# A change to a kernel

A Trainium2 kernel in raw Bass. Each change is traced through the code before it is run; then its result is given, and at the end why.

## The inputs

From the reference program:

~~~python
D_MODEL = 1024
BATCH = 1
SEQ = 128
DEPTH = 1
DEC_BATCH = 1
DEC_SEQ = 256
PAST_LEN = 128
GRID_W = 64
N_HEADS = 8
HEAD_DIM = 64
V_DIM = 2 * HEAD_DIM
AXIS_DIM = HEAD_DIM // 2
ROPE_THETA = 10000.0
N_FOURIER_GROUPS = 4
FOURIER_GROUP = D_MODEL // N_FOURIER_GROUPS
D_FF = 2816
N_EXPERTS = 8
TOP_K = 2
Q_BLOCK = 128
EPS = 1e-6
SUBLN_EPS = 1e-5
N_MOD = 6
LAMBDA_INIT_0 = 0.8 - 0.6 * math.exp(-0.3 * 0)
kernel_name = "hybrid_diffattn_fnet_prefix_diffusion_step"
F32 = jnp.float32
_drawn_inputs = setup_inputs
def setup_inputs(seed: int = 0) -> dict:
    key = jax.random.key(seed)
    ks = iter(jax.random.split(key, 40))
    nrm = lambda shape, s: jax.random.normal(next(ks), shape, F32) * s
    gain = lambda n: 1.0 + 0.02 * jax.random.normal(next(ks), (n,), F32)
    d = D_MODEL
    inv_d = d ** -0.5
    return {
        "x_prompt": nrm((BATCH, SEQ, d), 1.0),
        "x_sample": nrm((DEC_BATCH, DEC_SEQ, d), 1.0),
        "c": nrm((DEC_BATCH, d), 1.0),
        "cache_k_0": nrm((DEC_BATCH, PAST_LEN, N_HEADS, 2 * HEAD_DIM), 1.0),
        "cache_v_0": nrm((DEC_BATCH, PAST_LEN, N_HEADS, V_DIM), 1.0),
        "c_ctx": nrm((d,), 1.0),
        "ada_w_0": nrm((d, N_MOD * d), 0.5 * inv_d),
        "ada_b_0": nrm((N_MOD * d,), 0.02),
        "norm1_g_0": gain(d),
        "norm2_g_0": gain(d),
        "w_qkv_0": nrm((d, 3 * N_HEADS * 2 * HEAD_DIM), inv_d),
        "lambda_q1_0": nrm((HEAD_DIM,), 0.1),
        "lambda_k1_0": nrm((HEAD_DIM,), 0.1),
        "lambda_q2_0": nrm((HEAD_DIM,), 0.1),
        "lambda_k2_0": nrm((HEAD_DIM,), 0.1),
        "subln_g_0": gain(V_DIM),
        "w_o_0": nrm((N_HEADS * V_DIM, d), inv_d),
        "w_gu_0": nrm((d, 2 * D_FF), inv_d),
        "w_down_0": nrm((D_FF, d), D_FF ** -0.5),
        "ada_w_1": nrm((d, N_MOD * d), 0.5 * inv_d),
        "ada_b_1": nrm((N_MOD * d,), 0.02),
        "norm1_g_1": gain(d),
        "norm2_g_1": gain(d),
        "w_fourier_1": nrm((d, d), inv_d),
        "w_router_1": nrm((d, N_EXPERTS), inv_d),
        "w_gu_e_1": nrm((N_EXPERTS, d, 2 * D_FF), inv_d),
        "w_down_e_1": nrm((N_EXPERTS, D_FF, d), D_FF ** -0.5),
        "final_norm_g": gain(d),
    }
def setup_inputs(seed=0):
    import zlib
    import numpy as np
    out = dict(_drawn_inputs(seed))
    spreads = {}
    factors = {'norm1_g_0': 3.117,
     'norm2_g_0': 5.082,
     'lambda_k1_0': 3.571,
     'lambda_q2_0': 3.299,
     'lambda_k2_0': 4.447,
     'subln_g_0': 8.0,
     'norm1_g_1': 52.994,
     'norm2_g_1': 8.987,
     'final_norm_g': 9.599,
     'cache_k_0': 8.0,
     'cache_v_0': 8.0}
    for name, (base, spread) in spreads.items():
        noise = np.random.default_rng([zlib.crc32(name.encode()), seed]).standard_normal(out[name].shape)
        drawn = base * np.exp(spread * noise) if base else spread * noise
        out[name] = __import__('jax').numpy.asarray(drawn.astype(out[name].dtype))
    for name, factor in factors.items():
        out[name] = (out[name] * factor).astype(out[name].dtype)
    return out
~~~

## The kernel

This version passes the check below. Parts that the changes do not touch are left out, as marked.

~~~python
from contextlib import ExitStack
import numpy as np
import concourse.bass as bass
from concourse import mybir
F32 = mybir.dt.float32
F32R = mybir.dt.float32r
I32 = mybir.dt.int32
U32 = mybir.dt.uint32
ALU = mybir.AluOpType
ACT = mybir.ActivationFunctionType
AX = mybir.AxisListType
P = 128
D = 1024
KC = D // P
TILES = 3
TOK = TILES * P
# ... lines 17 to 19 left out
HD = 64
# ... lines 21 to 27 left out
HALF = 512
UNIT = 2048
RAW = 6
RING = 3
# ... lines 32 to 44 left out
def ada_at(item):
    if not 0 <= item < ITEMS or item % TILES:
        return []
    first = 2 * (item // TILES)
    return [(2 + m // KC, m % KC) for m in range(first, first + 2)]
def ada_complete(item):
    before = ada_at(item - 1)
# ... lines 52 to 68 left out
STREAM = stream_before_experts()
SPLIT_AT = [u for u, it in enumerate(STREAM) if it[0] != "ada"]
ADA_AT = [u for u, it in enumerate(STREAM) if it[0] == "ada"]
# ... lines 72 to 75 left out
MOE_U0 = len(STREAM)
EXTRA = (2 * TOK) // (P + 1)
CHUNKS = ((0, 1024), (1024, 1024), (2048, 768))
NC = len(CHUNKS)
# ... lines 80 to 84 left out
def moe_units():
    def gu(e, c):
# ... lines 87 to 103 left out
def build(nc, t):
    with ExitStack() as ctx:
        def sb(name, shape, dt=F32, stack=ctx):
            return stack.enter_context(nc.sbuf_tensor(name, shape, dt))
        def sem(name):
            return ctx.enter_context(nc.semaphore(name))
        ps = ctx.enter_context(nc.psum_tensor("ps", [P, 8, HALF], F32))
        raw = sb("raw", [P, RAW, UNIT])
# ... lines 112 to 115 left out
        gates = sb("gates", [P, HALF])
        lane = sb("lane", [P, 6])
        gbc = sb("gbc", [P, 2, D])
        ident = sb("ident", [P, P])
        iota = sb("iota", [P, P])
# ... lines 121 to 128 left out
        modv = sb("modv", [P, 6, 2, KC, 2])
        mod_a = sb("mod_a", [P, 4, KC, 2])
        sub_g = sb("sub_g", [P, 1])
        lamv = sb("lamv", [P, 4, HD])
        lams = sb("lams", [P, 4])
# ... lines 134 to 139 stand in the diff
        mhalf = sb("mhalf", [P, 24])
        o_ssq = sb("o_ssq", [P, TILES, HEADS])
        o_msq = sb("o_msq", [P, TILES, HEADS])
        o_rstd = sb("o_rstd", [P, TILES, HEADS])
        nmx = sb("nmx", [P, 2, 2])
# ... lines 145 to 183 left out
        def over(stack_fn):
            with ExitStack() as s:
                return stack_fn(s)
        def phase_h(s):
            return (sb("h_hi", [P, KC, TOK], F32R, s), sb("h_lo", [P, KC, TOK], F32R, s))
# ... lines 189 to 192 left out
        h_hi, h_lo = over(phase_h)
        qT, kT, prob, amap, aT = over(phase_attn)
        def dense(s):
            sb("skip_h", [P, 2, KC, TOK], F32, s)
            h32 = sb("h32", [P, KC, TOK], F32, s)
            xn = sb("xn", [P, TILES, D], F32, s)
            dft_ch = sb("dft_ch", [P, 2, HALF], F32, s)
            dft_p = sb("dft_p", [P, 2, P], F32, s)
            dft_s = sb("dft_s", [P, 2, 2, 256], F32, s)
            with ExitStack() as q:
                v = sb("v", [P, TILES, D], F32, q)
                cos = sb("cos", [P, 2, HD], F32, q)
                sin = sb("sin", [P, 2, HD], F32, q)
                rope_a = sb("rope_a", [P, HALF], F32, q)
                rope_b = sb("rope_b", [P, HALF], F32, q)
            with ExitStack() as q:
                ff_hi = sb("ff_hi", [P, 2, 2, TOK], F32R, q)
# ... lines 210 to 220 stand in the diff
        zeros = over(zero_tile)
        def first_or_last(s):
            with ExitStack() as q:
                rows = sb("rows", [P, TILES, D], F32, q)
            with ExitStack() as q:
                acc = sb("acc", [P, TILES, D], F32, q)
            sb("rows_space", [P, TILES, D], F32, s)
            return rows, acc
        def rows_or_last(s):
            with ExitStack() as q:
                pair = (sb("xg", [P, D], F32, q), sb("y_rows", [P, D], F32, q))
# ... lines 232 to 252 left out
        def experts(s):
            return (first_or_last(s), rows_or_last(s), sb("et", [P, D], F32, s),
                    sb("ring_hi_more", [P, UNIT], F32R, s), sb("ring_lo_more", [P, UNIT], F32R, s),
                    one_or_other(s),
                    sb("eh", [P, D], F32, s), parts_or_choice(s),
                    sb("sel", [P, 2, TILES, P], F32, s), sb("selx", [P, TILES, P], F32, s),
                    sb("selT", [P, TOK], F32R, s))
        ((rows, acc), (xg, y_rows, y_hi, y_lo, sel_y), et, ring_hi_more, ring_lo_more, (xe, (x_tok, x_hT, x_y)),
         eh, (eh_hi, eh_lo, sel_h), sel, selx, selT) = over(experts)
        choice = [sel[:, 0], sel[:, 1], sel_y[:, 0], sel_y[:, 1], sel_h[:, 0], sel_h[:, 1], sel_h[:, 2], selx[:]]
        ehi = [ring_hi[:, i, :] for i in range(RING)] + [ring_hi_more[:]]
        elo = [ring_lo[:, i, :] for i in range(RING)] + [ring_lo_more[:]]
        rows_dram = nc.dram_tensor("rows_dram", (TOK, D), F32, kind="Internal").ap()
        acc_dram = nc.dram_tensor("acc_dram", (TOK + P, D), F32, kind="Internal").ap()
        kbuf = h32[:].rearrange("p k m -> p (k m)").rearrange("p (t n) -> p t n", t=TILES)
# ... lines 268 to 274 stand in the diff
        x_loaded, cvecs_loaded, ident_loaded, lam_loaded = map(sem, ("x_loaded", "cvecs_loaded", "ident_loaded", "lam_loaded"))
        rope_loaded, cache_loaded, dft_loaded, route_loaded, final_g_loaded = map(
# ... lines 277 to 282 stand in the diff
        mrow_ready, modT_ps, modv_ready, mod_a_ready = map(
            sem, ("mrow_ready", "modT_ps", "modv_ready", "mod_a_ready"))
        ssq_ready, msq_ready, rstd_ready, xn_ready, xT_ps, h32_ready, h32_upper, hhi_ready, hlo_ready, x_upd = map(
            sem, ("ssq_ready", "msq_ready", "rstd_ready", "xn_ready", "xT_ps", "h32_ready", "h32_upper", "hhi_ready", "hlo_ready", "x_upd"))
        qkv_acc, qkv_sb, rope_done, ctx_stored = map(sem, ("qkv_acc", "qkv_sb", "rope_done", "ctx_stored"))
        qkT_ps, qT_sb, kT_sb, score_ps, negmax, exp_done, a_ready, aT_ps, aT_sb, o_ps, o_sb = map(
            sem, ("qkT_ps", "qT_sb", "kT_sb", "score_ps", "negmax", "exp_done", "a_ready", "aT_ps", "aT_sb", "o_ps", "o_sb"))
        o_ep, o_sum, o_ms, o_rs, on_ready = map(sem, ("o_ep", "o_sum", "o_ms", "o_rs", "on_ready"))
# ... lines 291 to 298 stand in the diff
            sem, ("tokT_ps", "rows_ready", "rows_stored", "zero_ready", "acc_zeroed"))
        sel_ready, idx_ps, idx_first, idx_ready, selT_ps, selT_sb, xg_loaded, xe_ps, xe_hi_ready, xe_lo_ready = map(
            sem, ("sel_ready", "idx_ps", "idx_first", "idx_ready", "selT_ps", "selT_sb", "xg_loaded", "xe_ps",
                  "xe_hi_ready", "xe_lo_ready"))
        et_ready, ea_ready, eh_ready, ehT_ps, eh_hi_ready, eh_lo_ready = map(
            sem, ("et_ready", "ea_ready", "eh_ready", "ehT_ps", "eh_hi_ready", "eh_lo_ready"))
        y_sb, y_sent, acc_loaded, ey_hi_ready, ey_lo_ready, comb_ps, comb_sb, y_ready, y_stored, cnt_ready, xch = map(
            sem, ("y_sb", "y_sent", "acc_loaded", "ey_hi_ready", "ey_lo_ready", "comb_ps", "comb_sb", "y_ready",
                  "y_stored", "cnt_ready", "xch"))
        meta_ready, x_sel, x_selT_ps, x_tok_ps, x_selT_sb, x_tok_sb, x_used = map(
            sem, ("meta_ready", "x_sel", "x_selT_ps", "x_tok_ps", "x_selT_sb", "x_tok_sb", "x_used"))
        x_idx_ps, x_idx_sb, x_rows_loaded = map(sem, ("x_idx_ps", "x_idx_sb", "x_rows_loaded"))
        x_tanh, x_h_half, x_h, x_hT_ps, x_hT_sb, x_y_sb, x_comb_ps, x_comb_sb = map(
            sem, ("x_tanh", "x_h_half", "x_h", "x_hT_ps", "x_hT_sb", "x_y_sb", "x_comb_ps", "x_comb_sb"))
        x_loaded_w = [sem(f"x_loaded_w{i}") for i in range(RING)]
        block = ctx.enter_context(nc.Block())
# ... lines 315 to 321 stand in the diff
            return w.rearrange("(k p) (u n) -> p k u n", p=P, u=2)[:, kh * 4:kh * 4 + 4, :, c * 256:c * 256 + 256]
        def down_source(w, c):
            return w.rearrange("(s p) n -> p s n", p=P)[:, 2 * c:2 * c + 2, :]
        def slot_view(slot, kind):
            s = raw[:, slot, :]
            if kind == "gu":
# ... lines 328 to 330 left out
            if kind == "ada":
# ... lines 332 to 334 left out
            return MOE0 + last_of(kind, e, c) + 1
        def moe_source(m):
            kind, e, c, n = MU[m]
            if kind == "gu":
                at, w = CHUNKS[c]
# ... lines 340 to 347 stand in the diff
                dst = slot_view(slot, kind)
                if kind == "ada":
                    src = ada_rows[a // 3][:, b, (a % 3) * UNIT:(a % 3 + 1) * UNIT]
                elif kind == "gu":
# ... lines 352 to 357 stand in the diff
                    for g in range(2):
# ... lines 359 to 374 stand in the diff
                    sp.dma_start(x[:, 1:3, :], t["x_sample"].rearrange("b (t p) n -> (b p) t n", p=P)).then_inc(x_loaded, 16)
# ... lines 376 to 382 stand in the diff
                if MU[m][0] == "gu":
                    dst = dst.rearrange("p (u n) -> p u n", u=2)
                sp.dma_start(dst, moe_source(m)).then_inc(raw_loaded[slot], 16)
            sp.wait_ge(meta_ready, 1)
            blocks = sp.value_load(meta[0:1, EXTRA:EXTRA + 1], min_val=0, max_val=EXTRA)
            sp.wait_ge(lo_ready, MOE0 + NM)
            with sp.If(blocks > 0):
                with sp.Fori(0, EXTRA) as b:
                    e = sp.value_load(meta[0:1, bass.ds(b, 1)], min_val=0, max_val=N_EXP - 1)
                    for m, (kind, c, kh) in enumerate(FFN_UNITS):
                        if m < RING:
                            sp.wait_ge(x_sel, b + 1)
                        else:
                            sp.wait_ge(x_used, NU * b + m - RING + 1)
                        load(m % RING, kind, c, kh, (t["w_gu_e_1"][e], t["w_down_e_1"][e]), x_loaded_w)
            sp.end_ifs()
            sp.wait_ge(ctx_stored, 32)
            sp.wait_ge(y_stored, 48)
        x_unit_loaded, x_slot_total = [], [0] * RING
        for m in range(NU):
            x_slot_total[m % RING] += 32 if FFN_UNITS[m][0] == "gu" else 16
            x_unit_loaded.append(x_slot_total[m % RING])
# ... lines 405 to 411 stand in the diff
            per_slot[(MOE_U0 + m) % RAW] += 16
# ... lines 413 to 418 stand in the diff
        def _(pool):
            def load_bias(g):
                b = t[f"ada_b_{g // 3}"]
                for j in range(4):
                    src = b[(g % 3) * UNIT + j * HALF:(g % 3) * UNIT + (j + 1) * HALF]
                    pool.dma_start(mrow[32 * j:32 * j + 32, g % 2, :],
                                   src.partition_broadcast(32)).then_inc(bias_loaded[g], 16)
# ... lines 426 to 431 left out
            def link(ins):
                chain[0] += 1
                ins.then_inc(xch, 1)
                pool.wait_ge(xch, chain[0])
            def total(out, a):
                lead = (slice(None),) * (len(a.shape) - 1)
                for w in (4, 2, 1):
                    lower, upper = a[lead + (slice(0, w),)], a[lead + (slice(w, 2 * w),)]
                    dst = lower if w > 1 else (out.unsqueeze(2) if len(a.shape) == 3 else out)
# ... lines 441 to 470 left out
            def norm_pool(n):
                for k in range(TILES):
                    pool.wait_ge(ssq_ready, 3 * n + k + 1)
                    pool.tensor_scalar(msq[:, n, k:k + 1], ssq[:, n, k:k + 1], 1.0 / D, EPS,
                                       ALU.mult, ALU.add).then_inc(msq_ready, 1)
# ... lines 476 to 481 left out
            for c, name in enumerate(("rope_cos", "rope_sin")):
                pool.dma_start((cos, sin)[c][:], t[name].rearrange("(t p) n -> p t n", p=P)).then_inc(rope_loaded, 16)
# ... lines 484 to 486 left out
            pool.dma_start(dft_ch[:], t["dft_ch"].rearrange("(k p) n -> p k n", p=P)).then_inc(dft_loaded, 16)
            pool.dma_start(dft_p[:], t["dft_p"].rearrange("p (k n) -> p k n", k=2)).then_inc(dft_loaded, 16)
            pool.dma_start(dft_s[:], t["dft_s"].rearrange("(k p) (c n) -> p k c n", p=P, c=2)).then_inc(dft_loaded, 16)
            pool.dma_start(iota[:], t["iota"]).then_inc(route_loaded, 16)
            pool.dma_start(tri[:], t["tri"]).then_inc(route_loaded, 16)
            pool.dma_start(wr[:], t["w_router_1"].rearrange("(k p) n -> p k n", p=P)).then_inc(route_loaded, 16)
# ... lines 493 to 498 left out
            for i in range(ITEMS):
# ... lines 500 to 509 left out
                pool.tensor_scalar(o_msq[:, k, h:h + 1], o_ssq[:, k, h:h + 1], 1.0 / P, o_eps[:, k, h:h + 1],
                                   ALU.mult, ALU.add).then_inc(o_ms, 1)
                pool.wait_ge(o_ms, i + 1)
                pool.tensor_tensor(o_rstd[:, k, h:h + 1], o_msq[:, k, h:h + 1], mhalf[:, 0:1],
                                   ALU.pow).then_inc(o_rs, 1)
                pool.wait_ge(o_rs, i + 1)
                rows = obuf[:, k, h * P:(h + 1) * P]
# ... lines 517 to 522 stand in the diff
            pool.wait_ge(zero_ready, 1)
# ... lines 524 to 529 stand in the diff
            def bring_rows(e):
                if e:
                    pool.wait_ge(xe_ps, 2 * e)
                pool.indirect_dma_start(xg[:], None, rows_dram, bass.IndirectOffsetOnAxis(ap=pick_to[:, e:e + 1], axis=0)
                                        ).then_inc(xg_loaded, 16)
            def send_rows(e):
# ... lines 536 to 538 left out
                pool.indirect_dma_start(acc_dram, bass.IndirectOffsetOnAxis(ap=send_to[:, e:e + 1], axis=0), y_rows[:],
                                        None, compute_op=ALU.add).then_inc(y_sent, 16)
# ... lines 541 to 552 left out
            pool.dma_start(acc[:], acc_dram[0:TOK, :].rearrange("(t p) n -> p t n", p=P)).then_inc(acc_loaded, 16)
# ... lines 554 to 564 left out
        def _(act):
            act.dma_start(ident[:], t["ident"]).then_inc(ident_loaded, 16)
            row = 0
            for name, n in (("norm1_g_0", 8), ("norm2_g_0", 8), ("norm1_g_1", 8), ("norm2_g_1", 8), ("subln_g_0", 1)):
                act.dma_start(gvecs[row:row + n, :], t[name].rearrange("(k p) -> k p", p=P)).then_inc(gvecs_loaded, 16)
# ... lines 570 to 628 left out
            for s in range(len(QKV_UNITS) + 1):
                if s + 2 < len(QKV_UNITS):
                    split_hi(QKV0 + s + 2)
                if s and QKV_UNITS[s - 1][2] == 1:
                    n = QKV_UNITS[s - 1][1]
                    dst = (qbuf, kbuf, v)[n // 2]
# ... lines 635 to 671 left out
            for k in range(TILES):
                act.wait_ge(xT_ps, 3 + k + 1)
# ... lines 674 to 686 left out
            for s in range(NU + 1):
                if s and FFN_UNITS[s - 1][0] == "gu" and FFN_UNITS[s - 1][2] == 1:
# ... lines 689 to 692 left out
                    for j in range(2):
                        act.activation(tnh[:, j, :], ps[:, 2 * j, 0:TOK], ACT.Tanh, scale=0.5).then_inc(tanh_ready, 1)
                    if c >= 2:
                        act.wait_ge(unit_used, FFN0 + FFN_UNITS.index(("down", c - 2, 0)) + 1)
                    for j in range(2):
                        act.wait_ge(ffh_ready, 2 * c + j + 1)
                        act.activation(ff_hi[:, c % 2, j, :], hb[:, j, :], ACT.Copy).then_inc(ffhi_ready, 1)
                if s + 2 < NU:
                    split_hi(FFN0 + s + 2)
                if 3 <= s < 7:
# ... lines 703 to 719 stand in the diff
            split_hi(WF0 + 3)
            def hi(m):
                wait_moe_loaded(act, m)
                w = width(m)
                act.wait_ge(unit_used, MOE0 + max(0, m - RINGM + 1))
                act.activation(ehi[m % RINGM][:, 0:w], raw[:, (MOE_U0 + m) % RAW, 0:w], ACT.Copy).then_inc(hi_ready, 1)
# ... lines 726 to 733 left out
            for k in range(TILES):
                act.wait_ge(tokT_ps, 2 * k + 2)
                act.activation(rows[:, k, :].rearrange("p (a n) -> p a n", a=2), ps[:, 2 * k:2 * k + 2, :],
                               ACT.Copy).then_inc(rows_ready, 1)
# ... lines 738 to 742 left out
            def high_xe(e, half, bank):
                act.wait_ge(xe_ps, 2 * e + half + 1)
                act.activation(xe[:, e % 2, 0, 4 * half:4 * half + 4, :],
                               ps[:, bank, :].rearrange("p (k n) -> p k n", k=4), ACT.Copy).then_inc(xe_hi_ready, 1)
            def high_eh(e, c):
                if NC * e + c:
                    act.wait_ge(unit_used, used_by("down", *((e, c - 1) if c else (e - 1, NC - 1))))
                for half in range(2):
                    n = min(4, CHUNKS[c][1] // P - 4 * half)
                    act.wait_ge(ehT_ps, 2 * (NC * e + c) + half + 1)
                    act.activation(eh_hi[:, 4 * half:4 * half + n, :],
                                   ps[:, 6 + half, 0:n * P].rearrange("p (s n) -> p s n", s=n),
                                   ACT.Copy).then_inc(eh_hi_ready, 1)
            def tanh_gate(e, c):
                w = CHUNKS[c][1]
                act.wait_ge(unit_used, used_by("gu", e, c))
# ... lines 759 to 835 left out
        def _(dve):
            chain = [0]
            def link(ins):
                chain[0] += 1
                ins.then_inc(vch, 1)
                dve.wait_ge(vch, chain[0])
# ... lines 842 to 865 left out
            def ada_rows_out(g):
                dve.wait_ge(ada_used, KC * (g + 1))
                dve.wait_ge(bias_loaded[g], 64)
                dve.tensor_tensor(mrow[:, g % 2, :], ps[:, 7, :], mrow[:, g % 2, :], ALU.add).then_inc(mrow_ready, 1)
                if g in GATE_GROUPS:
                    n = GATE_GROUPS.index(g)
                    dve.wait_ge(mrow_ready, g + 1)
                    if n == 0:
                        dve.wait_ge(lane_loaded, 16)
                        ins = dve.tensor_scalar(gates[:], mrow[:, g % 2, :], lane[:, g:g + 1], None, ALU.mult)
                    else:
                        dve.wait_ge(gates_ready, n)
                        ins = dve.scalar_tensor_tensor(gates[:], mrow[:, g % 2, :], lane[:, g:g + 1], gates[:],
                                                       ALU.mult, ALU.add)
                    ins.then_inc(gates_ready, 1)
            def ada_cols_out(g):
                dve.wait_ge(modT_ps, g + 1)
                src = ps[:, 7, :].rearrange("p (q j r) -> p q j r", q=4, j=4)
                for c in range(2):
                    ins = dve.tensor_copy(
                        modv[:, g, :, :, c].rearrange("p v (h q) -> p (v h) q", h=2).rearrange("p j q -> p q j"),
                        src[:, :, :, c])
                ins.then_inc(modv_ready, 1)
# ... lines 889 to 900 left out
            def norm_dve(n, turned, split, meanwhile=None):
                gs, vs, gc, vc, row = NORMS[n]
# ... lines 903 to 909 left out
                for k in range(TILES):
                    dve.wait_ge(xT_ps, 3 * turned + k + 1)
# ... lines 912 to 916 left out
                    ins.then_inc(h32_ready, 1)
# ... lines 918 to 928 left out
            def rope(n):
                buf = (qbuf, kbuf)[n // 2]
                for k in (1, 2):
# ... lines 932 to 936 left out
                    table = lambda a: a[:, k - 1, :].unsqueeze(1).to_broadcast([P, 8, HD])
                    dve.tensor_tensor(g8(rope_a[:]), g8(xs), table(cos), ALU.mult)
                    halves = lambda a: a.rearrange("p g (a f r) -> p g a f r", a=2, f=2)
                    for f in range(2):
                        for a in range(2):
                            ins = dve.tensor_tensor(halves(g8(rope_b[:]))[:, :, a, f, :], halves(g8(xs))[:, :, a, 1 - f, :],
                                                    halves(table(sin))[:, :, a, f, :], ALU.mult)
# ... lines 944 to 955 stand in the diff
            def queries_turned(h):
                dve.wait_ge(qkT_ps, h + 1)
                if h >= 2:
                    dve.wait_ge(score_ps, 3 * (h - 1))
                dve.tensor_scalar(qT[:, h % 2, :], ps[:, 5, 0:TOK], SCALE, None, ALU.mult).then_inc(qT_sb, 1)
                dve.tensor_copy(kT[:, h % 2, :], ps[:, 6, :]).then_inc(kT_sb, 1)
            def row_max(i):
                n = P if i % 3 == 0 else TOK
# ... lines 964 to 966 left out
            def difference(i):
# ... lines 968 to 974 left out
                dve.scalar_tensor_tensor(amap[:, i % 2, 0:n], prob[:, i % 2, 1, 0:n], l1[:, i % 2:i % 2 + 1],
                                         prob[:, i % 2, 0, 0:n], ALU.mult, ALU.add).then_inc(a_ready, 1)
            def out_rows(i):
                h, k = i // 3, i % 3
                dve.wait_ge(o_ps, i + 1)
                dve.tensor_copy(obuf[:, k, h * P:(h + 1) * P], ps[:, 5, TOK:HALF]).then_inc(o_sb, 1)
# ... lines 981 to 1000 left out
            for k in range(TILES):
                dve.wait_ge(hhi_ready, 3 + k + 1)
                for q in range(2):
                    part = (slice(None), slice(4 * q, 4 * q + 4), slice(k * P, (k + 1) * P))
# ... lines 1005 to 1007 left out
            def add_projection(w, n, first):
                for k in range(TILES):
# ... lines 1010 to 1015 left out
                    cols = slice(n * HALF, (n + 1) * HALF)
# ... lines 1017 to 1031 left out
            def add_y(c, n):
# ... lines 1033 to 1035 left out
                else:
                    dve.wait_ge(unit_used, FFN0 + FFN_UNITS.index(("down", c, 0)) + 1)
                dst = yacc[:, k, half * HALF:(half + 1) * HALF]
                if c == 0:
                    dve.tensor_copy(dst, ps[:, 4 + n % 3, :]).then_inc(y_added, 1)
                else:
                    dve.wait_ge(y_added, 6 * (c - 1) + n + 1)
                    dve.tensor_tensor(dst, ps[:, 4 + n % 3, :], dst, ALU.add).then_inc(y_added, 1)
            for s in range(NU + 1):
# ... lines 1045 to 1064 left out
                if s == 0:
                    ada_rows_out(4)
            def add_gated(buf, n):
                k, cols = n // 2, slice((n % 2) * HALF, (n % 2 + 1) * HALF)
                link(dve.tensor_tensor(buf[:, k, cols], buf[:, k, cols], gbc[:, COND[k], cols], ALU.mult))
                dve.tensor_tensor(x[:, k, cols], x[:, k, cols], buf[:, k, cols], ALU.add).then_inc(x_upd, 1)
            dve.wait_ge(gbc_sb, 8)
            for n in range(6):
                add_y(FFC - 1, n)
# ... lines 1074 to 1093 stand in the diff
            norm_dve(3, 4, None)
            def lo(m):
                w = width(m)
                dve.wait_ge(hi_ready, MOE0 + m + 1)
                dve.tensor_tensor(elo[m % RINGM][:, 0:w], raw[:, (MOE_U0 + m) % RAW, 0:w],
                                  ehi[m % RINGM][:, 0:w].bitcast(F32), ALU.subtract).then_inc(lo_ready, 1)
            dve.wait_ge(route_loaded, 48)
            dve.wait_ge(ident_loaded, 16)
            link(dve.tensor_tensor_reduce(o_junk[:], ident[:], iota[:], 1.0, 0.0, ALU.mult, ALU.add, pidx[:]))
            for k in range(TILES):
                dve.tensor_scalar(vals[:, k, :, 0], pidx[:].to_broadcast([P, N_EXP]), float(P * k + 1), None, ALU.add)
# ... lines 1105 to 1124 left out
            dve.tensor_tensor(mask[:], oh1[:], oh2[:], ALU.add).then_inc(mask_ready, 1)
# ... lines 1126 to 1181 left out
            def fold(n):
                k, cols = n // 2, slice((n % 2) * HALF, (n % 2 + 1) * HALF)
# ... lines 1184 to 1215 left out
            def add_to_x(n, count, added):
                k, half = n // 2, n % 2
                cols = slice(half * HALF, (half + 1) * HALF)
# ... lines 1219 to 1259 left out
        def _(pe):
# ... lines 1261 to 1264 left out
            def ada_unit(g, k):
                n = KC * g + k
                u = ADA_AT[n]
                wait_loaded(pe, u)
                if k == 0 and g:
                    pe.wait_ge(modv_ready, g)
                if k == 0 and g >= 4:
                    pe.wait_ge(gbc_sb, 4 * (g - 3))
                for j in range(4):
                    ins = pe.matmul(ps[32 * j:32 * j + 32, 7, :], cond[:, k, :],
                                    raw[:, u % RAW, j * HALF:(j + 1) * HALF], start=(k == 0), stop=(k == KC - 1))
                ins.then_inc(ada_used, 1)
# ... lines 1277 to 1302 left out
            def spread_gate(q, j, bank=7):
                layer, second = q // 2, q % 2
                g = 3 * layer + 1 + second
                pe.wait_ge(gates_ready, (2, 3, 4, 4)[q])
                if bank == 7 and j:
                    pe.wait_ge(gbc_sb, 4 * q + j)
                elif bank == 7 and q < 3:
                    pe.wait_ge(modv_ready, 4 + q)
                elif bank == 7:
                    pe.wait_ge(gbc_sb, 4 * q)
                c, half = j // 2, j % 2
                row = 32 * (2 * second + half) + 2 * g + c
                pe.matmul(ps[:, bank, :], ident[:, row:row + 1].to_broadcast([P, P]), gates[:],
                          start=True, stop=True).then_inc(gbc_ps, 1)
            turn_normed(0)
            ada_turn(0)
            def project(first, n, kh, s, banks, acc_sem, acc_base, hsem, hbase, after_tile=None):
                pe.wait_ge(lo_ready, first + s + 1)
                slot = (first + s) % RING
                for k in range(TILES):
                    if hsem is not None:
                        pe.wait_ge(hsem, hbase + k + 1)
                    for q in range(4):
                        kc = kh * 4 + q
                        cols = slice(k * P, (k + 1) * P)
# ... lines 1328 to 1343 left out
            def turn_heads(h):
# ... lines 1345 to 1353 left out
                cols = slice(h * P, (h + 1) * P)
# ... lines 1355 to 1377 left out
            def values(i):
                h, k = i // 3, i % 3
                cols = slice(h * P, (h + 1) * P)
# ... lines 1381 to 1407 left out
            def projection(first, w, hsem, hbase, after_tile):
                for s in range(4):
                    n, kh = s // 2, s % 2
# ... lines 1411 to 1428 left out
            for s, (kind, c, kh) in enumerate(FFN_UNITS):
                if s == 0:
                    continue
                pe.wait_ge(lo_ready, FFN0 + s + 1)
                slot = (FFN0 + s) % RING
                if kind == "gu":
                    if kh == 0 and c:
                        pe.wait_ge(ffh_ready, 2 * c)
                    for q in range(4):
                        for b in range(4):
                            w = q * HALF + (b % 2) * 256 + (b // 2) * P
                            cols = slice(w, w + P)
# ... lines 1441 to 1443 left out
                else:
                    pe.wait_ge(fflo_ready, 2 * c + 2)
                    for n in range(6):
# ... lines 1447 to 1449 left out
                        for j in range(2):
                            cols = slice(k * P, (k + 1) * P)
                            w = slice(j * D + half * HALF, j * D + (half + 1) * HALF)
                            ins = mm3(ps[:, 4 + n % 3, :], ff_hi[:, c % 2, j, cols], ff_lo[:, c % 2, j, cols],
                                      ring_hi[:, slot, w], ring_lo[:, slot, w], j == 0, j == 1)
# ... lines 1455 to 1457 left out
                if s == 1:
                    ada_turn(4)
                if 2 <= s < 6:
                    spread_gate(1, s - 2)
            def fill(k):
# ... lines 1463 to 1502 stand in the diff
            for k in range(TILES):
                pe.wait_ge(h32_ready, 9 + k + 1)
                pe.wait_ge(h32_upper, 9 + k + 1)
                for q in range(KC):
                    ins = pe.matmul(ps[:, 6, k * N_EXP:(k + 1) * N_EXP], h32[:, q, k * P:(k + 1) * P], wr[:, q, :],
# ... lines 1508 to 1571 left out
            for m in range(NM):
                kind, e, c, n = MU[m]
                before = (e, c - 1) if c else (e - 1, NC - 1)
# ... lines 1575 to 1623 left out
            with pe.If(blocks > 0):
                with pe.Fori(0, EXTRA) as b:
# ... lines 1626 to 1644 left out
                    for m, (kind, c, kh) in enumerate(FFN_UNITS):
# ... lines 1646 to 1649 left out
                        slot = m % RING
# ... lines 1651 to 1679 left out
def shape_constants():
    f = np.float32
    rows = 256 // 64
    row = np.repeat(np.arange(rows), 64).astype(f)
# ... lines 1684 to 1693 left out
    return {
        "ident": np.eye(128, dtype=f),
        "lane": (np.arange(128)[:, None] % 32 // 2 == np.arange(6)[None, :]).astype(f),
        "iota": np.tile(np.arange(128, dtype=f), (128, 1)),
# ... lines 1698 to 1719 left out
~~~

## The check

Each version is built for the chip and then run in the instruction-level simulator with its race detector on. The run must end, and the outputs must be finite and agree with the reference within bounds. A version can fail by a data race, a semaphore race, a deadlock, NaN or inf, wrong values, a read of memory that it has not written, or a refusal by the build. The simulator fills memory that was never written with NaN and refuses most reads of bytes that still belong to an earlier tile.

## Change 1, to the kernel above

~~~diff
--- before.py
+++ after.py
@@ -134,6 +134,9 @@
         junk = sb("junk", [P, HD])
         o_junk = sb("o_junk", [P, P])
         lam = sb("lam", [P, 1])
+        w_row = sb("w_row", [P, 4])
+        row_idx = sb("row_idx", [P, 8], I32)
+        first_k = sb("first_k", [P, 4])
         ssq = sb("ssq", [P, 5, TILES])
         msq = sb("msq", [P, 5, TILES])
         rstd = sb("rstd", [P, 5, TILES])
@@ -210,11 +213,9 @@
                 ff_lo = sb("ff_lo", [P, 2, 2, TOK], F32R, q)
                 tnh = sb("tnh", [P, 2, TOK], F32, q)
                 hb = sb("hb", [P, 2, TOK], F32, q)
-            with ExitStack() as q:
-                f_sin = sb("f_sin", [P, TILES, D], F32, q)
-            return h32, xn, dft_ch, dft_p, dft_s, v, cos, sin, rope_a, rope_b, ff_hi, ff_lo, tnh, hb, f_sin
+            return h32, xn, dft_ch, dft_p, dft_s, v, cos, sin, rope_a, rope_b, ff_hi, ff_lo, tnh, hb
         (h32, xn, dft_ch, dft_p, dft_s, v, cos, sin, rope_a, rope_b,
-         ff_hi, ff_lo, tnh, hb, f_sin) = over(dense)
+         ff_hi, ff_lo, tnh, hb) = over(dense)
         def zero_tile(s):
             sb("skip_dense", [P, 2 * KC * TOK + KC * TOK + TILES * D + 2 * HALF + 2 * P + 4 * 256 + TILES * D], F32, s)
             return sb("zeros", [P, D], F32, s)
@@ -268,7 +269,7 @@
         qbuf = xn
         obuf = xn
         yacc = xn
-        f_cos = xn
+        waves = xn[:].rearrange("p t n -> p (t n)").rearrange("p (u t g k) -> p u t g k", u=2, t=TILES, g=4)
         final_g = mrow[:, 0:2, :].rearrange("p a n -> p (a n)")
         raw_loaded = [sem(f"raw_loaded{i}") for i in range(RAW)]
         hi_ready, lo_ready, unit_used, ada_used = map(sem, ("hi_ready", "lo_ready", "unit_used", "ada_used"))
@@ -277,6 +278,7 @@
             sem, ("rope_loaded", "cache_loaded", "dft_loaded", "route_loaded", "final_g_loaded"))
         lane_loaded, gates_ready, gvecs_loaded, xn_last, cnt_ps, x_scaled, cols_ready = map(
             sem, ("lane_loaded", "gates_ready", "gvecs_loaded", "xn_last", "cnt_ps", "x_scaled", "cols_ready"))
+        odd_loaded = [sem(f"odd_loaded{i}") for i in range(4)]
         bias_loaded = [sem(f"bias_loaded{g}") for g in range(6)]
         const_ready, vecsT_ps, vecsT_sb, cond_tanh, cond_ready, vch, lam_exp, lam_sum = map(
             sem, ("const_ready", "vecsT_ps", "vecsT_sb", "cond_tanh", "cond_ready", "vch", "lam_exp", "lam_sum"))
@@ -291,8 +293,8 @@
         gbc_ps, gbc_sb, proj_acc = map(sem, ("gbc_ps", "gbc_sb", "proj_acc"))
         tanh_ready, ffh_ready, ffhi_ready, fflo_ready, y_ps, y_added = map(
             sem, ("tanh_ready", "ffh_ready", "ffhi_ready", "fflo_ready", "y_ps", "y_added"))
-        dft1_ps, dft1_act, dft1_dve, dft2_ps, ft_hi, ft_lo = map(
-            sem, ("dft1_ps", "dft1_act", "dft1_dve", "dft2_ps", "ft_hi", "ft_lo"))
+        dft1_ps, dft1_act, dft1_dve, dft2_ps, mid_ps, ft_even, ft_sum, ft_hi, ft_lo, dft_ready, rows_known = map(
+            sem, ("dft1_ps", "dft1_act", "dft1_dve", "dft2_ps", "mid_ps", "ft_even", "ft_sum", "ft_hi", "ft_lo", "dft_ready", "rows_known"))
         logit_ps, r_neg, r_exp, mask_ready, pos_ps = map(
             sem, ("logit_ps", "r_neg", "r_exp", "mask_ready", "pos_ps"))
         tokT_ps, rows_ready, rows_stored, zero_ready, acc_zeroed = map(
@@ -315,7 +317,6 @@
         w_rows = {
             "qkv": t["w_qkv_0"].rearrange("(k p) n -> p k n", p=P),
             "wo": t["w_o_0"].rearrange("(k p) n -> p k n", p=P),
-            "wf": t["w_fourier_1"].rearrange("(k p) n -> p k n", p=P),
         }
         ada_rows = [t[f"ada_w_{l}"].rearrange("(k p) n -> p k n", p=P) for l in range(2)]
         def gu_source(w, c, kh):
@@ -340,8 +341,25 @@
                 return t["w_gu_e_1"][e].rearrange("(k p) (u n) -> p k u n", p=P, u=2)[:, n, :, at:at + w]
             at = CHUNKS[c][0] + 256 * n
             return t["w_down_e_1"][e][at:at + 256, :].rearrange("(p s) n -> p (s n)", s=2)
+        WAVE_BANKS = (4, 2, 0, 4)
         GATE_BANKS = (7, 3, 4, 5)
         NORMS = ((0, 0, 0, 1, 16), (1, 1, 2, 0, 24), (3, 0, 3, 1, 32), (4, 1, 5, 0, 40))
+        def slot_free(eng, before):
+            if STREAM[before][0] == "ada":
+                eng.wait_ge(ada_used, ADA_AT.index(before) + 1)
+            else:
+                eng.wait_ge(lo_ready, SPLIT_AT.index(before) + 1)
+        def wave_pieces(kh):
+            out = []
+            for j in range(2):
+                g = 2 * kh + j
+                out.append((32 * g, 256 * g, P - 32 * g, 2 * j))
+                if g:
+                    out.append((0, 256 * g + P - 32 * g, 32 * g, 2 * j))
+            return out
+        def turned(src, g):
+            cut = P - 32 * g
+            return [(slice(32 * g, P), src[:, :, 0:cut])] + ([(slice(0, 32 * g), src[:, :, cut:P])] if g else [])
         @block.sync
         def _(sp):
             def load(slot, kind, a, b, source=None, loaded=raw_loaded):
@@ -352,6 +370,11 @@
                     src = gu_source(source[0], a, b)
                 elif kind == "down":
                     src = down_source(source[1], a)
+                elif kind == "wf":
+                    for first, row, n, j in wave_pieces(b):
+                        sp.dma_start(dst[first:first + n, j, :],
+                                     t["w_fourier_1"][row:row + n, a * HALF:(a + 1) * HALF]).then_inc(loaded[slot], 16)
+                    return
                 else:
                     src = w_rows[kind][:, b * 4:b * 4 + 4, a * HALF:a * HALF + HALF]
                 if kind == "gu":
@@ -359,16 +382,11 @@
                         sp.dma_start(dst[:, :, g, :], src[:, :, g, :]).then_inc(loaded[slot], 16)
                 else:
                     sp.dma_start(dst, src).then_inc(loaded[slot], 16)
-            def slot_free(before):
-                if STREAM[before][0] == "ada":
-                    sp.wait_ge(ada_used, ADA_AT.index(before) + 1)
-                else:
-                    sp.wait_ge(lo_ready, SPLIT_AT.index(before) + 1)
             for r, src in enumerate((t["c_ctx"], t["c"].rearrange("b n -> (b n)"))):
                 sp.dma_start(cvecs[8 * r:8 * r + 8, :], src.rearrange("(k p) -> k p", p=P)).then_inc(cvecs_loaded, 16)
             for u, (kind, a, b) in enumerate(STREAM):
                 if u >= RAW:
-                    slot_free(u - RAW)
+                    slot_free(sp, u - RAW)
                 load(u % RAW, kind, a, b, (t["w_gu_0"], t["w_down_0"]))
                 if u == 3:
                     sp.dma_start(x[:, 0, :], t["x_prompt"].rearrange("b p n -> (b p) n")).then_inc(x_loaded, 16)
@@ -376,7 +394,7 @@
             for m in range(NM):
                 slot = (MOE_U0 + m) % RAW
                 if m < RAW:
-                    slot_free(MOE_U0 + m - RAW)
+                    slot_free(sp, MOE_U0 + m - RAW)
                 else:
                     sp.wait_ge(lo_ready, MOE0 + m - RAW + 1)
                 dst = raw[:, slot, 0:width(m)]
@@ -405,7 +423,7 @@
         per_slot = [0] * RAW
         loaded_at = []
         for u, (kind, a, b) in enumerate(STREAM):
-            per_slot[u % RAW] += 32 if kind == "gu" else 16
+            per_slot[u % RAW] += 32 if kind == "gu" else 16 * len(wave_pieces(b)) if kind == "wf" else 16
             loaded_at.append(per_slot[u % RAW])
         moe_loaded = []
         for m in range(NM):
@@ -413,6 +431,8 @@
             moe_loaded.append(per_slot[(MOE_U0 + m) % RAW])
         def wait_loaded(eng, u):
             eng.wait_ge(raw_loaded[u % RAW], loaded_at[u])
+            if STREAM[u][0] == "wf":
+                eng.wait_ge(odd_loaded[u - MOE_U0 + 4], 32)
         def wait_moe_loaded(eng, m):
             eng.wait_ge(raw_loaded[(MOE_U0 + m) % RAW], moe_loaded[m])
         @block.gpsimd
@@ -517,6 +537,8 @@
                 pool.tensor_scalar(rows, rows, o_rstd[:, k, h:h + 1], None, ALU.mult).then_inc(on_ready, 1)
             pool.wait_ge(modv_ready, 4)
             load_bias(5)
+            pool.wait_ge(dft_loaded, 48)
+            pool.tensor_copy(dft_ch[:, :, 256:257], dft_ch[:, :, P:P + 1]).then_inc(dft_ready, 1)
             norm_pool(1)
             pool.wait_ge(fflo_ready, 2 * FFC)
             pool.memset(zeros[:], 0.0).then_inc(zero_ready, 1)
@@ -524,6 +546,16 @@
             for k in range(4):
                 pool.dma_start(acc_dram[k * P:(k + 1) * P, :], zeros[:]).then_inc(acc_zeroed, 16)
             norm_pool(2)
+            pool.wait_ge(rows_known, 1)
+            halves_of_rows = t["w_fourier_1"].rearrange("k (h n) -> (k h) n", h=2)
+            for u in range(MOE_U0 - 4, MOE_U0):
+                _, n, kh = STREAM[u]
+                slot_free(pool, u - RAW)
+                for j in range(2):
+                    i = 2 * (2 * kh + j) + n
+                    pool.indirect_dma_start(raw[:, u % RAW, (2 * j + 1) * HALF:(2 * j + 2) * HALF], None, halves_of_rows,
+                                            bass.IndirectOffsetOnAxis(ap=row_idx[:, i:i + 1], axis=0)
+                                            ).then_inc(odd_loaded[u - MOE_U0 + 4], 16)
             pool.wait_ge(modv_ready, 6)
             pool.dma_start(final_g, t["final_norm_g"].partition_broadcast(P)).then_inc(final_g_loaded, 16)
             norm_pool(3)
@@ -703,17 +735,25 @@
                     keep_gate(1, s - 3)
             norm_rows(2)
             modulate(2, 3, None)
+            for k in range(TILES):
+                act.wait_ge(dft1_ps, 2 * k + 1)
+                act.wait_ge(xT_ps, 3 * 3 + 3)
+                for g in range(2):
+                    src = ps[:, 2 * k, g * 256:(g + 1) * 256].rearrange("p (u n) -> p u n", u=2)
+                    for to, part in turned(src, g):
+                        ins = act.activation(waves[:, :, k, g, to], part, ACT.Copy)
+                ins.then_inc(dft1_act, 1)
             split_hi(WF0)
+            for g in range(5):
+                if g < 4:
+                    act.wait_ge(dft2_ps, g + 1)
+                    if g >= 2:
+                        act.wait_ge(ft_sum, g - 1)
+                    act.activation(tnh[:, g % 2, :], ps[:, WAVE_BANKS[g], 0:TOK], ACT.Copy).then_inc(ft_even, 1)
+                if g:
+                    act.wait_ge(ft_sum, g)
+                    act.activation(h_hi[:, 2 * g - 2:2 * g, :], h32[:, 2 * g - 2:2 * g, :], ACT.Copy).then_inc(ft_hi, 1)
             split_hi(WF0 + 1)
-            for n in range(0, 12, 2):
-                k, g = n // 4, n % 4
-                act.wait_ge(dft1_ps, n + 1)
-                act.wait_ge(xT_ps, 3 * 3 + 3)
-                act.activation(f_cos[:, k, g * 256:(g + 1) * 256], ps[:, n % 6, 0:256], ACT.Copy)
-                act.activation(f_sin[:, k, g * 256:(g + 1) * 256], ps[:, n % 6, 256:512], ACT.Copy).then_inc(dft1_act, 1)
-            for k in range(KC):
-                act.wait_ge(dft2_ps, k + 1)
-                act.activation(h_hi[:, k, :], ps[:, k % 6, 0:TOK], ACT.Copy).then_inc(ft_hi, 1)
             split_hi(WF0 + 2)
             for j in range(4):
                 keep_gate(2, j)
@@ -944,12 +984,32 @@
                     link(ins)
                     dve.tensor_tensor(xs, rope_a[:], rope_b[:], ALU.add).then_inc(rope_done, 1)
                     dve.wait_ge(rope_done, 2 * n + k)
+            def rows_of_waves():
+                dve.wait_ge(route_loaded, 48)
+                dve.wait_ge(ident_loaded, 16)
+                for r in range(2):
+                    ins = dve.tensor_scalar(gates[:, r * P:(r + 1) * P], iota[:], -1.0, 256.0, ALU.mult, ALU.add)
+                link(ins)
+                for r in range(2):
+                    ins = dve.memset(gates[:, r * P:r * P + 1], float(P))
+                link(ins)
+                for g in range(4):
+                    link(dve.tensor_tensor_reduce(o_junk[:], ident[:], gates[:, P - 32 * g:2 * P - 32 * g], 1.0, 0.0,
+                                                  ALU.mult, ALU.add, w_row[:, g:g + 1]))
+                dve.tensor_scalar(first_k[:], ident[:].rearrange("p (g j) -> p g j", g=4)[:, :, 0], -1.0, 1.0,
+                                  ALU.mult, ALU.add)
+                for i in range(8):
+                    g, h = i // 2, i % 2
+                    ins = dve.tensor_scalar(row_idx[:, i:i + 1], w_row[:, g:g + 1], 2.0, float(512 * g + h), ALU.mult, ALU.add)
+                ins.then_inc(rows_known, 1)
             split_lo(QKV0 + 1)
             for s in range(len(QKV_UNITS) + 2):
                 if s + 2 < len(QKV_UNITS):
                     split_lo(QKV0 + s + 2)
                 if 2 <= s < 10 and s % 2 == 0:
                     rope(s // 2 - 1)
+                if s == 6:
+                    rows_of_waves()
                 if s == 10:
                     ada_rows_out(1)
                     ada_cols_out(1)
@@ -1074,20 +1134,34 @@
                 dve.wait_ge(y_added, 6 * (FFC - 1) + n + 1)
                 add_gated(yacc, n)
             norm_dve(2, 3, None)
-            for n in range(1, 12, 2):
-                k, g = n // 4, n % 4
-                dve.wait_ge(dft1_ps, n + 1)
-                dve.tensor_copy(f_cos[:, k, g * 256:(g + 1) * 256], ps[:, n % 6, 0:256])
-                dve.tensor_copy(f_sin[:, k, g * 256:(g + 1) * 256], ps[:, n % 6, 256:512]).then_inc(dft1_dve, 1)
+            for k in range(TILES):
+                dve.wait_ge(dft1_ps, 2 * k + 2)
+                for g in range(2, 4):
+                    src = ps[:, 2 * k + 1, (g - 2) * 256:(g - 1) * 256].rearrange("p (u n) -> p u n", u=2)
+                    for to, part in turned(src, g):
+                        ins = dve.tensor_copy(waves[:, :, k, g, to], part)
+                ins.then_inc(dft1_dve, 1)
             split_lo(WF0)
+            def low_waves(g):
+                dve.wait_ge(ft_hi, g + 1)
+                both = slice(2 * g, 2 * g + 2)
+                dve.tensor_tensor(h_lo[:, both, :], h32[:, both, :], h_hi[:, both, :].bitcast(F32),
+                                  ALU.subtract).then_inc(ft_lo, 1)
+            for g in range(4):
+                even, odd = tnh[:, g % 2, :], ps[:, WAVE_BANKS[g] + 1, 0:TOK]
+                dve.wait_ge(ft_even, g + 1)
+                dve.scalar_tensor_tensor(h32[:, 2 * g, :], odd, first_k[:, g:g + 1], even, ALU.mult, ALU.add)
+                link(dve.tensor_tensor(h32[:, 2 * g + 1, :], even, odd, ALU.subtract))
+                dve.wait_ge(mid_ps, 1)
+                quarter = slice(32 * g, 32 * g + 1)
+                dve.tensor_copy(h32[quarter, 2 * g + 1, :], ps[quarter, 6, 0:TOK]).then_inc(ft_sum, 1)
+                if g:
+                    low_waves(g - 1)
+            low_waves(3)
+            ada_rows_out(5)
             split_lo(WF0 + 1)
-            for k in range(KC):
-                dve.wait_ge(ft_hi, k + 1)
-                dve.tensor_tensor(h_lo[:, k, :], ps[:, k % 6, 0:TOK], h_hi[:, k, :].bitcast(F32),
-                                  ALU.subtract).then_inc(ft_lo, 1)
-            ada_rows_out(5)
+            ada_cols_out(5)
             split_lo(WF0 + 2)
-            ada_cols_out(5)
             split_lo(WF0 + 3)
             add_projection(1, 0, WF0)
             add_projection(1, 1, WF0)
@@ -1463,40 +1537,51 @@
                 for a in range((0, 1, 3)[k], (1, 3, 3)[k]):
                     ada_unit(5, a)
             turn_normed(2, fill)
-            for k in range(3, 6):
+            for k in range(3, 5):
                 ada_unit(5, k)
-            pe.wait_ge(h32_ready, 9)
-            pe.wait_ge(h32_upper, 9)
             pe.wait_ge(dft_loaded, 48)
-            for n in range(12):
-                k, g = n // 4, n % 4
-                if n >= 6:
-                    pe.wait_ge(dft1_act if n % 2 == 0 else dft1_dve, (n - 6) // 2 + 1)
-                for q in range(2):
-                    ins = pe.matmul(ps[:, n % 6, :], h32[:, 2 * g + q, k * P:(k + 1) * P], dft_ch[:, q, :],
-                                    start=(q == 0), stop=(q == 1))
-                ins.then_inc(dft1_ps, 1)
-            ada_unit(5, 6)
-            pe.wait_ge(dft1_act, 6)
-            pe.wait_ge(dft1_dve, 6)
-            for q in range(KC):
-                cols = slice(q * P, (q + 1) * P)
-                if q >= 6:
-                    pe.wait_ge(ft_lo, q - 5)
-                pe.matmul(ps[:, q % 6, 0:P], f_cos[:, 0, cols], dft_p[:, 0, :], start=True, stop=False)
-                pe.matmul(ps[:, q % 6, 0:P], f_sin[:, 0, cols], dft_p[:, 1, :], start=False, stop=True)
-                for k in range(2):
-                    pe.matmul(ps[:, q % 6, P:TOK], f_cos[:, 1 + k, cols], dft_s[:, k, 0, :], start=(k == 0), stop=False)
-                    ins = pe.matmul(ps[:, q % 6, P:TOK], f_sin[:, 1 + k, cols], dft_s[:, k, 1, :],
-                                    start=False, stop=(k == 1))
+            pe.wait_ge(dft_ready, 1)
+            for k in range(TILES):
+                pe.wait_ge(h32_ready, 6 + k + 1)
+                pe.wait_ge(h32_upper, 6 + k + 1)
+                for g in range(4):
+                    out = ps[:, 2 * k + g // 2, (g % 2) * 256:(g % 2 + 1) * 256].rearrange("p (u n) -> p u n", u=2)
+                    for q in range(2):
+                        ins = pe.matmul(out, h32[:, 2 * g + q, k * P:(k + 1) * P],
+                                        dft_ch[:, q, :].rearrange("p (u n) -> p u n", u=2)[:, :, 0:P],
+                                        start=(q == 0), stop=(q == 1))
+                    if g % 2:
+                        ins.then_inc(dft1_ps, 1)
+            for k in range(5, 7):
+                ada_unit(5, k)
+            pe.wait_ge(dft1_act, TILES)
+            pe.wait_ge(dft1_dve, TILES)
+            for k in range(TILES):
+                for g in range(4):
+                    table, cols = (dft_p[:, 0, :], slice(0, P)) if k == 0 else (dft_s[:, k - 1, 0, :], slice(P, TOK))
+                    ins = pe.matmul(ps[32 * g:32 * g + 32, 6, cols], waves[:, 1, k, g, 32 * g:32 * g + 32], table,
+                                    start=(k < 2), stop=(k != 1))
+            ins.then_inc(mid_ps, 1)
+            for g in range(4):
+                if g == 3:
+                    pe.wait_ge(ft_sum, 1)
+                for u in range(2):
+                    bank = WAVE_BANKS[g] + u
+                    pe.matmul(ps[:, bank, 0:P], waves[:, u, 0, g, :], dft_p[:, u, :], start=True, stop=True)
+                    for k in range(2):
+                        ins = pe.matmul(ps[:, bank, P:TOK], waves[:, u, 1 + k, g, :], dft_s[:, k, u, :],
+                                        start=(k == 0), stop=(k == 1))
                 ins.then_inc(dft2_ps, 1)
             ada_unit(5, 7)
-            pe.wait_ge(ft_lo, KC)
             def turn_and_spread(s, k):
-                if (s, k) == (0, 0):
+                if (s, k) == (0, 1):
                     ada_turn(5)
-                elif 1 <= 3 * s + k < 5:
-                    spread_gate(2, 3 * s + k - 1)
+                elif 2 <= 3 * s + k < 6:
+                    spread_gate(2, 3 * s + k - 2)
+                if (s, k) == (0, 2):
+                    pe.wait_ge(ft_lo, 4)
+            pe.wait_ge(ft_sum, 3)
+            pe.wait_ge(ft_lo, 2)
             projection(WF0, 1, None, 0, turn_and_spread)
             turn_normed(3)
             pe.wait_ge(route_loaded, 48)
~~~

### Trace

1. Hunks in order.
 - `w_row`, `row_idx`, `first_k` are added, 64 bytes per partition.
 - `f_sin` is removed; `zero_tile` keeps its old `skip_dense` size.
 - `f_cos` becomes `waves`, a [P,2,3,4,128] view of `xn`.
 - Semaphores `odd_loaded[4]`, `mid_ps`, `ft_even`, `ft_sum`, `dft_ready`, `rows_known` are added.
 - `slot_free` takes an engine; `wave_pieces` and `turned` are added.
 - SP loads the even quarters of each `wf` unit in 3 or 4 pieces; the counts follow.
 - `wait_loaded` adds `odd_loaded`.
 - Pool patches `dft_ch` column 256 and gathers the odd quarters into `raw`.
 - ACT fills `waves`, `tnh`, `h_hi`.
 - DVE gets `rows_of_waves`, its `waves` copies, the sums into `h32`, and `low_waves`.
 - PE computes stage 1 in banks 0-5, the middle row in bank 6, stage 2 in `WAVE_BANKS`, and starts the projection on partial counts.

2. Space. `f_sin` was 12288 B, in a branch beside the ff branch of 6144+6144+3072+3072 = 18432 B, so its removal frees nothing at the peak. Growth is 64 B before padding. The total cannot be formed from the printed lines.

3. Algebra. Is `turned` consistent with the weight rows? For g=1, partitions 32..127 hold k=0..95 and 0..31 hold k=96..127. `wave_pieces(0)` gives (0,0,128,0), (32,256,96,2), (0,352,32,2), the same map. `gates[j]` is 256-j, with 128 at columns 0 and 128. The window starting at 128-32g gives partition p the value 256-k, or 128 at k=0. `row_idx` = 512g+2w+h selects half h of row 256g+w. The largest is 1536+510+1 = 2047, inside 2048 rows. Closed.

4. Middle row. Sine column 0 is replaced by cosine column 128, so `waves[:,1,...]` at partition position 32g carries k=128. `first_k[p,g]` is 0 at p=32g, so the foreign value is dropped from the even row. In row 2g+1, `even - odd` is overwritten there from `ps[quarter, 6]`. The link before that copy orders the double write. The matmul to `ps[32g:32g+32, 6]` has its column tile at 0/32/64/96, and quadrants are independent. Within one quadrant k=0 is complete, k=1 starts columns P:TOK, and k=2 accumulates there. The clear removes bits, not data (the Trainium skill, "PSUM — Partial Sum Buffer"). Values close.

5. Semaphore counts. kh=0 adds 48 and kh=1 adds 64, as `16 * len(wave_pieces(b))` says. `odd_loaded[i]` gets two increments of 16 and is awaited at 32. `dft1_ps` reaches 2k+1 after g=1 and 2k+2 after g=3, matching ACT and DVE. `dft1_act` and `dft1_dve` reach 3.

6. Deadlock in the ring of waits? ACT g=0 needs `dft2_ps` 1; DVE then posts `ft_sum` 1. ACT g=1 posts `ft_even` 2, waits `ft_sum` 1 and posts `ft_hi` 1. DVE g=1 posts `ft_sum` 2, then needs `ft_hi` 1. ACT g=2 waits `ft_sum` 1. PE g=3 waits `ft_sum` 1 before rewriting banks 4 and 5. The last ACT trip, g=4, waits `ft_sum` 4, and DVE's `low_waves(3)` takes `ft_hi` 4. No cycle. `ada_rows_out(5)` needs `ada_unit(5, 7)`, which stands before the `ft_sum` 3 wait on PE. `ada_cols_out(5)` is fed by `ada_turn(5)` at (0,1), and `spread_gate(2, 0)` at (0,2) follows it. No cycle.

7. `gates` as scratch at s == 6: the first printed gate writer is `ada_rows_out(1)` at s == 10, which overwrites it whole. The links finish the scratch reads. `iota` and `ident` are awaited. Closed on the printed lines.

8. Early start of stage 1: k=0 writes banks 0 and 1 after `h32_ready` 7 and `h32_upper` 7, where the old code waited for 9. This is safe if tile k is turned through banks 2k, 2k+1. The lines of `turn_normed` are left out, so this remains open. The banks of `project` are left out as well; banks 0-3 are free at `ft_sum` 3, banks 4-6 are not yet.

9. `waves` over `xn`: ACT waits `xT_ps` 12, and DVE has passed all three `xT_ps` waits in `norm_dve(2, 3, None)`. `h32` is rewritten only after `dft2_ps`, hence after every stage 1 read. Closed.

10. `tnh` is now live after the FFN. What shares its bytes? Past the common dense part, the ff branch has `ff_hi` at 0..6144, `ff_lo` at 6144..12288, `tnh` at 12288..15360 and `hb` at 15360..18432. `skip_dense` covers the common part exactly: 6144+3072+3072+1024+256+1024 elements. It then adds `TILES * D` = 3072 elements, which is 12288 B. `zeros` therefore lies at 12288..16384, over all of `tnh`. In the old code `f_sin` occupied 0..12288, beside `zeros`, and `tnh` was dead by then.

11. Is the new write ordered after the readers of `zeros`? Pool runs `pool.memset(zeros[:], 0.0)` after `fflo_ready` 2*FFC. It then issues four `pool.dma_start(acc_dram[k * P:(k + 1) * P, :], zeros[:]).then_inc(acc_zeroed, 16)`, and `norm_pool(2)` follows with no wait on `acc_zeroed`. ACT later runs `act.activation(tnh[:, g % 2, :], ...)` for g=0 after `dft2_ps` 1. The chain through `norm_pool(2)`, `h32_ready`, `dft1_ps` and `dft2_ps` proves only that the DMAs were issued. The memset itself is ordered by `zero_ready`.

12. Could another wait cover it? ACT's `split_hi(WF0)` comes first and, through `wait_loaded`, presumably takes `odd_loaded[0]` at 32. Those gathers are issued by Pool after the zero DMAs. The Trainium skill, "DMA: Bandwidth & Descriptors", says a later completion within one queue of one SDMA engine implies that earlier descriptors have finished reading, and that SWDGE posts from all 16 engines. This may protect the source bytes on the chip. The same page names the completion semaphore as the ordering an author has. No printed line makes ACT, or anything before it, wait for `acc_zeroed`. A detector that orders DMAs by their own semaphores sees a DMA read of `zeros` beside an ACT write of `tnh`.

13. Weighing. Values, counts and waits close. The strongest fault is the overlap of `tnh` with `zeros` without an `acc_zeroed` wait, softened by the queue order behind `odd_loaded`. The banks of step 8 are a second, weaker possibility of the same kind. The forecast is a data race, with a real chance of passing if the queue order is credited.

Verdict before the run: it fails with a data race (chance of passing: 39 in 100).

### Result

The version passed the check. It also gave the right result on a Trainium2 chip.

## Why change 1 passed

A near version was refused by the build:

~~~text
AssertionError: scalar_tensor_tensor: in0 and in1 cannot both be in PSUM; an instruction reads at most one non-scalar input from PSUM (copy one to SBUF first)
  line 1793, in kernel: build(nc, args)
  line 866, in build: @block.vector
  line 1144, in _: dve.scalar_tensor_tensor(h32[:, 2 * g, :], odd, first_k[:, g:g + 1], even, ALU.mult, ALU.add)
~~~

From that version to this one (the hunks that bear on the fault; 4 others are left out):

~~~diff
--- before.py
+++ after.py
@@ -293,6 +294,6 @@
         tanh_ready, ffh_ready, ffhi_ready, fflo_ready, y_ps, y_added = map(
             sem, ("tanh_ready", "ffh_ready", "ffhi_ready", "fflo_ready", "y_ps", "y_added"))
-        dft1_ps, dft1_act, dft1_dve, dft2_ps, mid_ps, ft_sum, ft_hi, ft_lo, dft_ready, rows_known = map(
-            sem, ("dft1_ps", "dft1_act", "dft1_dve", "dft2_ps", "mid_ps", "ft_sum", "ft_hi", "ft_lo", "dft_ready", "rows_known"))
+        dft1_ps, dft1_act, dft1_dve, dft2_ps, mid_ps, ft_even, ft_sum, ft_hi, ft_lo, dft_ready, rows_known = map(
+            sem, ("dft1_ps", "dft1_act", "dft1_dve", "dft2_ps", "mid_ps", "ft_even", "ft_sum", "ft_hi", "ft_lo", "dft_ready", "rows_known"))
         logit_ps, r_neg, r_exp, mask_ready, pos_ps = map(
             sem, ("logit_ps", "r_neg", "r_exp", "mask_ready", "pos_ps"))
@@ -742,7 +745,13 @@
                 ins.then_inc(dft1_act, 1)
             split_hi(WF0)
-            for g in range(4):
-                act.wait_ge(ft_sum, g + 1)
-                act.activation(h_hi[:, 2 * g:2 * g + 2, :], h32[:, 2 * g:2 * g + 2, :], ACT.Copy).then_inc(ft_hi, 1)
+            for g in range(5):
+                if g < 4:
+                    act.wait_ge(dft2_ps, g + 1)
+                    if g >= 2:
+                        act.wait_ge(ft_sum, g - 1)
+                    act.activation(tnh[:, g % 2, :], ps[:, WAVE_BANKS[g], 0:TOK], ACT.Copy).then_inc(ft_even, 1)
+                if g:
+                    act.wait_ge(ft_sum, g)
+                    act.activation(h_hi[:, 2 * g - 2:2 * g, :], h32[:, 2 * g - 2:2 * g, :], ACT.Copy).then_inc(ft_hi, 1)
             split_hi(WF0 + 1)
             split_hi(WF0 + 2)
@@ -1140,6 +1149,6 @@
                                   ALU.subtract).then_inc(ft_lo, 1)
             for g in range(4):
-                even, odd = ps[:, WAVE_BANKS[g], 0:TOK], ps[:, WAVE_BANKS[g] + 1, 0:TOK]
-                dve.wait_ge(dft2_ps, g + 1)
+                even, odd = tnh[:, g % 2, :], ps[:, WAVE_BANKS[g] + 1, 0:TOK]
+                dve.wait_ge(ft_even, g + 1)
                 dve.scalar_tensor_tensor(h32[:, 2 * g, :], odd, first_k[:, g:g + 1], even, ALU.mult, ALU.add)
                 link(dve.tensor_tensor(h32[:, 2 * g + 1, :], even, odd, ALU.subtract))
~~~

The riskiest new arithmetic is the sum and difference of the two stage 2 banks. `scalar_tensor_tensor` and the following `tensor_tensor` each take both `even` and `odd`. The near version set both to `ps[...]`, and the build refused the first: at most one non-scalar input may come from PSUM. The PSUM page adds that the chip would read the second as zeros without an error. Here ACT first copies the even bank with `act.activation(tnh[:, g % 2, :], ps[:, WAVE_BANKS[g], 0:TOK], ACT.Copy)`, and DVE waits `ft_even` at g + 1. `ft_sum` at g - 1 protects the two `tnh` halves, and `pe.wait_ge(ft_sum, 1)` protects reused banks 4 and 5.

The copy reuses bytes under `zeros`. ACT reaches it after `split_hi(WF0)`, which likely waits through `wait_loaded` for `odd_loaded[0]` at 32 (its body is not printed). Pool issues those gathers after the four DMAs that read `zeros`. By the DMA page, SWDGE posts from all 16 engines, and within one queue of an engine a later completion means that earlier descriptors finished reading. Only reads need ending here, so this suffices. The four hunks left out of the diff are not shown, and whatever they change was never tested apart: the build stopped the near version first.

The trace in hindsight. Steps 12 and 13 went wrong. Step 12 found the order behind `odd_loaded[0]`, then set it aside for "A detector that orders DMAs by their own semaphores", a behaviour that nothing printed supports. For the end of a source read, the rule the step had just cited is enough. The printed order, four `acc_dram` DMAs from `zeros` followed by gathers on the same Pool queue, favoured a pass. Step 11's "proves only that the DMAs were issued" holds for its chain, but the gather adds a second one.

No step visited operand legality: step 4 discusses `even - odd` without asking where each lies. Here `tnh` is SBUF and `odd` is PSUM, which closes it.

Step 3's "`gates[j]` is 256-j" holds per half only: index 128 + j also holds 256-j. Its result stands, as do the 64 B, the index 2047 and the overlap at 12288.

To carry over. When a combine step moves to reading matmul results directly, check that each Vector instruction has at most one PSUM tensor input. When a buffer is reused over a DMA's source, look for an awaited later DMA on the same queue and the same engines before calling it a race.
